# Gated delta-rule outputs transposed by VectorE blocks and a DRAM round trip instead of TensorE, with the MoBA gate scratch and queue waits adjusted

A Trainium2 kernel in Tile, reviewed for correctness before it was run.

## The reference

~~~python
import jax, jax.numpy as jnp
from jax import lax
import numpy as np
D_MODEL = 2048
BATCH = 1
SEQ = 256
DEPTH = 1
GDN_HEADS = 8
GDN_HEAD_DIM = 128
GDN_WIDTH = GDN_HEADS * GDN_HEAD_DIM
CONV_WIDTH = 4
GDN_CHUNK = 64
MOBA_HEADS = 8
MOBA_HEAD_DIM = 128
MOBA_WIDTH = MOBA_HEADS * MOBA_HEAD_DIM
MOBA_BLOCK = 256
MOBA_TOPK = 3
MOBA_QCHUNK = 128
NORM_EPS = 1e-6
NEG_INF = -1e30
SPLITS = (3 * GDN_WIDTH, GDN_WIDTH, GDN_HEADS, GDN_HEADS, 3 * MOBA_WIDTH, MOBA_WIDTH, D_MODEL, D_MODEL)
IN_WIDTH = 3 * GDN_WIDTH + GDN_WIDTH + 2 * GDN_HEADS + 3 * MOBA_WIDTH + MOBA_WIDTH + 2 * D_MODEL
kernel_name = "hybrid_gdn_moba_gated_merge"
def rms_norm(x, w):
    xf = x.astype(jnp.float32)
    y = xf * lax.rsqrt(jnp.mean(xf * xf, axis=-1, keepdims=True) + NORM_EPS)
    return (y * w.astype(jnp.float32)).astype(x.dtype)
def l2_normalize(x):
    return x * lax.rsqrt(jnp.sum(x * x, axis=-1, keepdims=True) + NORM_EPS)
def causal_depthwise_conv(x, w):
    K = w.shape[0]
    S = x.shape[1]
    xp = jnp.pad(x, ((0, 0), (K - 1, 0), (0, 0)))
    out = w[0] * xp[:, 0:S]
    for j in range(1, K):
        out = out + w[j] * xp[:, j:j + S]
    return out
def gated_delta_rule(q, k, v, beta, g):
    B, H, S, dk = q.shape
    dv = v.shape[-1]
    C = GDN_CHUNK
    N = S // C
    q = q * (dk ** -0.5)
    q = q.reshape(B, H, N, C, dk)
    k = k.reshape(B, H, N, C, dk)
    v = v.reshape(B, H, N, C, dv)
    beta = beta.reshape(B, H, N, C)
    g = jnp.cumsum(g.reshape(B, H, N, C), axis=-1)
    kb = k * beta[..., None]
    vb = v * beta[..., None]
    incl = jnp.tril(jnp.ones((C, C), dtype=bool))
    strict = jnp.tril(jnp.ones((C, C), dtype=bool), -1)
    decay = jnp.exp(jnp.where(incl, g[..., :, None] - g[..., None, :], NEG_INF))
    L = jnp.where(strict, jnp.einsum('bhnid,bhnjd->bhnij', kb, k) * decay, 0.0)
    eye = jnp.eye(C, dtype=jnp.float32)
    T = lax.linalg.triangular_solve(L + eye, jnp.broadcast_to(eye, L.shape), left_side=True, lower=True)
    u = jnp.einsum('bhnij,bhnje->bhnie', T, vb)
    w = jnp.einsum('bhnij,bhnjd->bhnid', T, kb * jnp.exp(g)[..., None])
    intra = jnp.where(incl, jnp.einsum('bhnid,bhnjd->bhnij', q, k) * decay, 0.0)
    qg = q * jnp.exp(g)[..., None]
    kdec = k * jnp.exp(g[..., -1:] - g)[..., None]
    g_last = jnp.exp(g[..., -1])
    xs = (jnp.moveaxis(qg, 2, 0), jnp.moveaxis(kdec, 2, 0), jnp.moveaxis(u, 2, 0),
          jnp.moveaxis(w, 2, 0), jnp.moveaxis(intra, 2, 0), jnp.moveaxis(g_last, 2, 0))
    def step(state, inp):
        qg_i, kd_i, u_i, w_i, a_i, gl_i = inp
        v_new = u_i - jnp.einsum('bhcd,bhde->bhce', w_i, state)
        o = jnp.einsum('bhcd,bhde->bhce', qg_i, state) + jnp.einsum('bhij,bhje->bhie', a_i, v_new)
        state = state * gl_i[..., None, None] + jnp.einsum('bhcd,bhce->bhde', kd_i, v_new)
        return state, o
    state0 = jnp.zeros((B, H, dk, dv), jnp.float32)
    _, o = lax.scan(step, state0, xs)
    return jnp.moveaxis(o, 0, 2).reshape(B, H, S, dv)
def moba_attention(q, k, v):
    B, S, H, d = q.shape
    NB = -(-S // MOBA_BLOCK)
    S_pad = NB * MOBA_BLOCK
    QC = MOBA_QCHUNK
    NQ = S // QC
    k_sel = min(MOBA_TOPK, NB)
    pad = ((0, 0), (0, S_pad - S), (0, 0), (0, 0))
    kp = jnp.pad(k, pad).reshape(B, NB, MOBA_BLOCK, H, d).transpose(0, 3, 1, 2, 4)
    vp = jnp.pad(v, pad).reshape(B, NB, MOBA_BLOCK, H, d).transpose(0, 3, 1, 2, 4)
    kmean = jnp.mean(kp.astype(jnp.float32), axis=3)
    qh = q.transpose(0, 2, 1, 3)
    gate = jnp.einsum('bhsd,bhnd->bhsn', qh.astype(jnp.float32), kmean)
    q_blk = jnp.arange(S) // MOBA_BLOCK
    fully_past = jnp.arange(NB)[None, :] < q_blk[:, None]
    gate = jnp.where(fully_past, gate, NEG_INF)
    _, idx = lax.top_k(gate, k_sel)
    q_steps = qh.reshape(B, H, NQ, QC, d).transpose(0, 2, 1, 3, 4).reshape(B * NQ, H, QC, d)
    idx_steps = idx.reshape(B, H, NQ, QC, k_sel).transpose(0, 2, 1, 3, 4).reshape(B * NQ, H, QC, k_sel)
    b_ids = jnp.repeat(jnp.arange(B, dtype=jnp.int32), NQ)
    c_ids = jnp.tile(jnp.arange(NQ, dtype=jnp.int32), B)
    scale = MOBA_HEAD_DIM ** -0.5
    hh = jnp.arange(H)[:, None, None]
    def step(args):
        qc, ic, b, c = args
        kb = kp[b]
        vb = vp[b]
        kg = kb[hh, ic]
        vg = vb[hh, ic]
        own = (c * QC) // MOBA_BLOCK
        ko = lax.dynamic_index_in_dim(kb, own, axis=1, keepdims=False)
        vo = lax.dynamic_index_in_dim(vb, own, axis=1, keepdims=False)
        s_past = jnp.einsum('hqd,hqjpd->hqjp', qc, kg, preferred_element_type=jnp.float32)
        s_past = s_past.reshape(H, QC, k_sel * MOBA_BLOCK)
        s_own = jnp.einsum('hqd,hpd->hqp', qc, ko, preferred_element_type=jnp.float32)
        t_abs = c * QC + jnp.arange(QC)
        slot_ok = jnp.arange(k_sel)[None, :] < (t_abs // MOBA_BLOCK)[:, None]
        slot_ok = jnp.broadcast_to(slot_ok[:, :, None], (QC, k_sel, MOBA_BLOCK)).reshape(QC, k_sel * MOBA_BLOCK)
        own_ok = (own * MOBA_BLOCK + jnp.arange(MOBA_BLOCK))[None, :] <= t_abs[:, None]
        mask = jnp.concatenate([slot_ok, own_ok], axis=-1)[None]
        s = jnp.concatenate([s_past, s_own], axis=-1) * scale
        p = jax.nn.softmax(jnp.where(mask, s, NEG_INF), axis=-1).astype(vg.dtype)
        p_past = p[..., :k_sel * MOBA_BLOCK].reshape(H, QC, k_sel, MOBA_BLOCK)
        p_own = p[..., k_sel * MOBA_BLOCK:]
        return (jnp.einsum('hqjp,hqjpd->hqd', p_past, vg)
                + jnp.einsum('hqp,hpd->hqd', p_own, vo))
    o = lax.map(step, (q_steps, idx_steps, b_ids, c_ids))
    return o.reshape(B, NQ, H, QC, d).transpose(0, 1, 3, 2, 4).reshape(B, S, H * d)
def hybrid_mixer(h, w_in, conv_w, a_log, dt_bias, gdn_norm_w, w_branch_a, w_branch_b, w_out):
    B, S, _ = h.shape
    proj = h @ w_in
    offsets = []
    acc = 0
    for n in SPLITS[:-1]:
        acc += n
        offsets.append(acc)
    gdn_qkv, gdn_z, gdn_b, gdn_a, moba_qkv, moba_z, gate_a, gate_b = jnp.split(proj, offsets, axis=-1)
    qkv = jax.nn.silu(causal_depthwise_conv(gdn_qkv, conv_w)).astype(jnp.float32)
    qa, ka, va = jnp.split(qkv, 3, axis=-1)
    to_heads = lambda t: t.reshape(B, S, GDN_HEADS, GDN_HEAD_DIM).transpose(0, 2, 1, 3)
    qa, ka, va = l2_normalize(to_heads(qa)), l2_normalize(to_heads(ka)), to_heads(va)
    beta = jax.nn.sigmoid(gdn_b.astype(jnp.float32)).transpose(0, 2, 1)
    g = (-jnp.exp(a_log.astype(jnp.float32))
         * jax.nn.softplus(gdn_a.astype(jnp.float32) + dt_bias.astype(jnp.float32))).transpose(0, 2, 1)
    oa = gated_delta_rule(qa, ka, va, beta, g).transpose(0, 2, 1, 3)
    oa = oa * lax.rsqrt(jnp.mean(oa * oa, axis=-1, keepdims=True) + NORM_EPS)
    za = gdn_z.astype(jnp.float32).reshape(B, S, GDN_HEADS, GDN_HEAD_DIM)
    oa = (oa * gdn_norm_w.astype(jnp.float32) * jax.nn.silu(za)).reshape(B, S, GDN_WIDTH).astype(h.dtype)
    u_a = oa @ w_branch_a
    qb, kb, vb = jnp.split(moba_qkv, 3, axis=-1)
    to_mh = lambda t: t.reshape(B, S, MOBA_HEADS, MOBA_HEAD_DIM)
    ob = moba_attention(to_mh(qb), to_mh(kb), to_mh(vb)).astype(h.dtype)
    ob = ob * jax.nn.silu(moba_z)
    u_b = ob @ w_branch_b
    merged = jax.nn.sigmoid(gate_a) * u_a + jax.nn.sigmoid(gate_b) * u_b
    return merged @ w_out
def setup_inputs(seed: int = 0) -> dict:
    key = jax.random.key(seed)
    ks = jax.random.split(key, 12)
    f32 = jnp.float32
    x = jax.random.normal(ks[0], (BATCH, SEQ, D_MODEL), f32)
    pre_norm_w = 1.0 + 0.05 * jax.random.normal(ks[1], (DEPTH, D_MODEL), f32)
    w_in = jax.random.normal(ks[2], (DEPTH, D_MODEL, IN_WIDTH), f32) * (D_MODEL ** -0.5)
    conv_w = jax.random.normal(ks[3], (DEPTH, CONV_WIDTH, 3 * GDN_WIDTH), f32) * (CONV_WIDTH ** -0.5)
    a_log = jnp.log(jax.random.uniform(ks[4], (DEPTH, GDN_HEADS), f32, minval=1.0, maxval=16.0))
    dt = jnp.exp(jax.random.uniform(ks[5], (DEPTH, GDN_HEADS), f32, minval=np.log(1e-3), maxval=np.log(1e-1)))
    dt_bias = dt + jnp.log(-jnp.expm1(-dt))
    gdn_norm_w = 1.0 + 0.05 * jax.random.normal(ks[6], (DEPTH, GDN_HEAD_DIM), f32)
    w_branch_a = jax.random.normal(ks[7], (DEPTH, GDN_WIDTH, D_MODEL), f32) * (GDN_WIDTH ** -0.5)
    w_branch_b = jax.random.normal(ks[8], (DEPTH, MOBA_WIDTH, D_MODEL), f32) * (MOBA_WIDTH ** -0.5)
    w_out = jax.random.normal(ks[9], (DEPTH, D_MODEL, D_MODEL), f32) * (D_MODEL ** -0.5)
    post_norm_w = 1.0 + 0.05 * jax.random.normal(ks[10], (DEPTH, D_MODEL), f32)
    return {"x": x, "pre_norm_w": pre_norm_w, "w_in": w_in, "conv_w": conv_w, "a_log": a_log,
            "dt_bias": dt_bias, "gdn_norm_w": gdn_norm_w, "w_branch_a": w_branch_a,
            "w_branch_b": w_branch_b, "w_out": w_out, "post_norm_w": post_norm_w}
def reference(x, pre_norm_w, w_in, conv_w, a_log, dt_bias, gdn_norm_w, w_branch_a, w_branch_b, w_out, post_norm_w):
    for l in range(DEPTH):
        h = rms_norm(x, pre_norm_w[l])
        y = hybrid_mixer(h, w_in[l], conv_w[l], a_log[l], dt_bias[l], gdn_norm_w[l],
                         w_branch_a[l], w_branch_b[l], w_out[l])
        x = x + rms_norm(y, post_norm_w[l])
    return x
_drawn_inputs = setup_inputs
def setup_inputs(seed=0):
    import zlib
    import numpy as np
    out = dict(_drawn_inputs(seed))
    spreads = {}
    factors = {}
    for name, (base, spread) in spreads.items():
        noise = np.random.default_rng([zlib.crc32(name.encode()), seed]).standard_normal(out[name].shape)
        drawn = base * np.exp(spread * noise) if base else spread * noise
        out[name] = __import__('jax').numpy.asarray(drawn.astype(out[name].dtype))
    for name, factor in factors.items():
        out[name] = (out[name] * factor).astype(out[name].dtype)
    return out
~~~

## The kernel before

This version passed the check below.

Parts that the change does not touch are left out, as marked.

~~~python
from contextlib import ExitStack
import concourse.bass as bass
import concourse.tile as tile
from concourse import mybir
from concourse.masks import make_identity
from concourse._compat import with_exitstack
F32 = mybir.dt.float32
F32R = mybir.dt.float32r
BF16 = mybir.dt.bfloat16
AF = mybir.ActivationFunctionType
ALU = mybir.AluOpType
AX = mybir.AxisListType
P = 128
EPS = 1e-6
NEG = -1e30
WARM = 2
WARM2 = 1
STATS = 1, 2, 4, 5
PG_WAIT = 3.5
PGT_WAIT = 1
D_WAIT = 6.5
SC_WAIT = 4
T_WAIT = (5, 4, 4, 4)
M_WAIT = 2
W_WAIT = 5
L_WAIT = 6
LC_WAIT = 5.5
INV = (0.56, 2)
SLOW = 8
V_WAIT1 = 3
V_WAIT2 = 6
SV_WAIT = 1
OS_WAIT = 3
A_WAIT1 = 1.5
A_WAIT2 = 1.5
A_WAIT3 = 5
A_WAIT4 = 1
G_WAIT = (4, 5)
ORDER = (
    "q0 mv0 zg0 q1 kq2 kq3 zg1 v0 v1 v2 ga0 zm0 zm1 mv1 v3 mk0 mk1 mk2 mk3 ga1 ga2 ua0 ua1"
).split()
class Halves:
    def __init__(self, *halves):
        self.halves = halves
    def __getitem__(self, i):
        p, k, *rest = i
        n = self.halves[0].shape[1]
        first = k.start if isinstance(k, slice) else k
        o = first // n * n
        k = slice(k.start - o, k.stop - o) if isinstance(k, slice) else k - o
        return self.halves[first // n][(p, k, *rest)]
class Queue:
    def __init__(self):
        self.items = []
        self.wait = 0.0
    def add(self, gen):
        self.items.append(gen)
    def tick(self):
        self.wait -= 0.5
        while self.items and self.wait <= 1e-6:
            try:
                self.wait += next(self.items[0])
            except StopIteration:
                self.items.pop(0)
        if not self.items:
            self.wait = 0.0
    def drain(self):
        while self.items:
            self.tick()
@with_exitstack
# ... lines 71 to 85 left out
):
    nc = tc.nc
    B, S, D = x.shape
    NT = S // P
    KT = D // P
    H = a_log.shape[1]
    HD = gdn_norm_w.shape[1]
    GW = H * HD
    NTAP = conv_w.shape[1]
    assert B == 1 and NT == 2 and HD == P and H == 8
    xf = x.rearrange("b s d -> (b s) d")
    of = out.rearrange("b s d -> (b s) d")
# ... lines 98 to 101 left out
    CQ, CK, CV, CZ = 0, GW, 2 * GW, 3 * GW
    CMQ = 4 * GW + 2 * H
    CMK, CMV, CMZ = CMQ + GW, CMQ + 2 * GW, CMQ + 3 * GW
    CGA = CMQ + 4 * GW
    CGB = CGA + D
    cst = ctx.enter_context(tc.tile_pool(name="cst", bufs=1))
    big = ctx.enter_context(tc.tile_pool(name="big", bufs=1))
    wraw = ctx.enter_context(tc.tile_pool(name="wraw", bufs=3))
    wspl = ctx.enter_context(tc.tile_pool(name="wspl", bufs=3))
    wk = ctx.enter_context(tc.tile_pool(name="wk", bufs=2))
    dram = ctx.enter_context(tc.tile_pool(name="dram", bufs=1, space=bass.MemoryType.DRAM))
    early = ExitStack()
    wf = early.enter_context(tc.tile_pool(name="wf", bufs=8))
    acc = ctx.enter_context(tc.tile_pool(name="acc", bufs=4, space=bass.MemoryType.PSUM))
    aux = ctx.enter_context(tc.tile_pool(name="aux", bufs=4, space=bass.MemoryType.PSUM))
    def acc_tile(name):
        return acc.tile([P, 512], F32, tag="acc", name=name)
    def aux_tile(name):
        return aux.tile([P, 512], F32, tag="aux", name=name)
    gq, vq, mq = Queue(), Queue(), Queue()
    aq, bq = Queue(), Queue()
    after = [0]
    extra = []
    held = []
    def tick():
        after[0] -= 0.5
        for q in (gq, vq, mq, *(() if held else (aq, bq)), *extra):
            q.tick()
    pin = tc.keep_in_program_order
    def mm(*args, **kwargs):
        return pin(nc.tensor.matmul(*args, **kwargs))
    def tr(*args):
        return pin(nc.tensor.transpose(*args))
    NCV = 3 * GW // P
    nba = 2 * H
    ZG = (0, 348, 696, GW + nba)
    ZW, ZBA = ZG[3] - ZG[2], GW - ZG[2]
    nrow = cst.tile([KT, P], F32, name="nrow")
    rawk = [big.tile([P, KT // 2, 512], F32, tag=f"g{i}", name=f"rawf_k{i}") for i in range(2)]
    ones = cst.tile([P, P], F32, name="ones")
    nc.vector.memset(ones, 1.0)
    warm = aux_tile("warm")
    for i in range(WARM):
        mm(warm[:, :P], ones, ones, start=True, stop=True)
    pfirst = [acc_tile(f"a_k0_{m}") for m in range(4)]
    zeros = rawk[1][:, KT // 2 - 1]
    nc.vector.memset(zeros, 0.0)
    mm(pfirst[0], ones, zeros, start=True, stop=False)
    nc.scalar.dma_start(rawk[0][:, 0, :P], w_in[:P, CK : CK + P])
    nc.scalar.dma_start(nrow, pre_norm_w.rearrange("o (k p) -> (o k) p", p=P))
    prow = big.tile([P, P], F32, tag="ga", name="prow")
    xall = big.tile([P, NT, D], F32, tag="u1", name="x")
    xs = [xall[:, t, :] for t in range(NT)]
    for c in range(KT // 2):
        for t in range(NT):
            cs = slice(c * 256, (c + 1) * 256)
            nc.sync.dma_start(xs[t][:, cs], xf[t * P : (t + 1) * P, cs])
        for k in range(2 * c, 2 * c + 2):
            c0 = 0 if k else P
            nc.sync.dma_start(rawk[k // 8][:, k % 8, c0:], w_in[k * P : (k + 1) * P, CK + c0 : CK + 512])
    ident = cst.tile([P, P], F32, name="ident")
    make_identity(nc, ident)
    rstd = cst.tile([P, NT], F32, name="rstd")
    epst = cst.tile([P, 1], F32, name="epst")
    nc.vector.memset(epst, EPS)
    pin(nc.scalar.copy(rstd, epst.to_broadcast([P, NT])))
    nc.vector.memset(prow, 0.0)
    nc.sync.dma_start(prow[0 : NTAP * NCV, :], conv_w.rearrange("o t (m p) -> (o t m) p", p=P))
    nc.sync.dma_start(prow[NTAP * NCV : NTAP * NCV + 1, :], gdn_norm_w)
    adrow = cst.tile([1, nba], F32, name="adrow")
    nc.sync.dma_start(adrow[:, :H], a_log)
    nc.sync.dma_start(adrow[:, H:], dt_bias)
    mask_t = cst.tile([P, P], F32, name="mask_t")
# ... lines 175 to 178 left out
    tri_u = cst.tile([P, P], F32, name="tri_u")
# ... lines 180 to 183 left out
    mask_m = cst.tile([P, 2 * P], F32, name="mask_m")
# ... lines 185 to 194 left out
    xps = [cst.tile([P, NTAP - 1 + S], F32, name=f"xp_{i}") for i in range(3)]
# ... lines 196 to 199 left out
    def split(raw, shape, name):
        splits[0] += 1
        pool = fourth[0] if fourth and splits[0] % 4 == 0 else wspl
        hi = pool.tile(shape, F32R, tag="hi", name=f"hi_{name}")
        lo = pool.tile(shape, F32R, tag="lo", name=f"lo_{name}")
        nc.scalar.copy(hi, raw)
        nc.vector.tensor_tensor(lo, raw, hi.bitcast(F32), op=ALU.subtract)
        return hi, lo
    ncol = cst.tile([P, KT], F32, name="ncol")
    hT = Halves(*(big.tile([P, KT // 2, 2 * S], F32R, tag=f"hT{i}", name=f"hT_{i}") for i in range(2)))
    ssx = cst.tile([P, NT, 4], F32, name="ssx")
    def turn(c):
        pts = [aux_tile(f"hTp_{c}_{i}") for i in range(1 if c else 2)]
        pts = [pts[0][:, :S], pts[-1][:, S:]]
        for k in range(2):
            for t in range(NT):
                f = (2 * c + k) * P
                tr(pts[k][:, t * P : (t + 1) * P], xs[t][:, f : f + P], ident)
        return pts
    def turned(c, pt):
        hi = wspl.tile([P, 2, 512], F32R, tag="hi", name=f"hi_k0_{c}")
        lo = wspl.tile([P, 2, 512], F32R, tag="lo", name=f"lo_k0_{c}")
        for i in range(2):
            k = 2 * c + i
            pr, raw = pt[i], rawk[k // 8][:, k % 8]
            begin = 0 if k else P
            if k == 0:
                pin(nc.scalar.copy(hi[:, i, :P], raw[:, :P]))
                pin(nc.vector.tensor_tensor(lo[:, i, :P], raw[:, :P], hi[:, i, :P].bitcast(F32), op=ALU.subtract))
            pin(nc.scalar.activation(hT[:, k, :S], pr, AF.Copy, scale=ncol[:, k : k + 1]))
            pin(nc.scalar.copy(hi[:, i, begin:], raw[:, begin:]))
            pin(
                nc.vector.scalar_tensor_tensor(
                    hT[:, k, S:], pr, ncol[:, k : k + 1], hT[:, k, :S].bitcast(F32), op0=ALU.mult, op1=ALU.subtract
                )
            )
            pin(
                nc.vector.tensor_tensor(
                    lo[:, i, begin:], raw[:, begin:], hi[:, i, begin:].bitcast(F32), op=ALU.subtract
                )
            )
            parts.append((hi[:, i], lo[:, i]))
    def stats(c):
        cs = slice(c * 512, (c + 1) * 512)
        for t in range(NT):
            j0 = wk.tile([P, 512], BF16, tag="jy", name=f"jx_{c}_{t}")
            if t == 0:
                pin(nc.scalar.activation(j0, xs[t][:, cs], AF.Square, accum_out=ssx[:, t, c : c + 1]))
            else:
                pin(
                    nc.vector.scalar_tensor_tensor(
# ... lines 251 to 253 left out
    nrstd = cst.tile([P, NT], F32, name="nrstd")
    qscale = cst.tile([P, NT], F32, name="qscale")
    dgs = [wf.tile([P, P], F32, tag="f256", name=f"dg_{t}") for t in range(NT)]
    def root():
        pin(nc.scalar.activation(rstd, rstd, AF.Sqrt, bias=epst, scale=1.0 / D))
    def factors():
        pin(nc.vector.reciprocal(rstd, rstd))
        pin(nc.vector.tensor_scalar_mul(nrstd, rstd, -1.0))
        pin(nc.vector.tensor_scalar_mul(qscale, rstd, float(HD) ** -0.5))
        for t in range(NT):
            pin(nc.vector.tensor_scalar_mul(dgs[t], ident, rstd[:, t : t + 1]))
    parts = []
    def first_products(k, part):
        for m in range(4):
            ms, pt = slice(m * P, (m + 1) * P), pfirst[m]
            if (k, m) == (0, 0):
                if part == 0:
# ... lines 271 to 274 left out
            elif part == 0:
                mm(pt, parts[k][0][:, ms], hT[:, k, :], start=(k == 0), stop=False)
            else:
                mm(pt[:, :S], parts[k][1][:, ms], hT[:, k, :S], start=False, stop=(k == KT - 1))
    pnc = aux_tile("pnc")
    tr(pnc[:, :KT], nrow, ident[:KT, :KT])
    pin(nc.vector.tensor_copy(ncol, pnc[:, :KT]))
    pt = turn(0)
    for i in range(WARM2):
        mm(warm[:, :P], ones, ones, start=True, stop=True)
    turned(0, pt)
    for c in range(KT // 2):
        for i, part in ((0, 0), (0, 1), (1, 0), (1, 1)):
            if (i, part) == ((1, 0), (0, 1), (0, 0), (0, 1))[min(c, 3)] and 2 * c + 2 < KT:
                if c < 3 or c % 2:
                    pts = [turn(c + 1 + j) for j in range(1 if c < 3 else 2)]
# ... lines 291 to 300 left out
    rrow = cst.tile([P, S], F32, name="rrow")
# ... lines 302 to 305 left out
    pcol = cst.tile([P, P], F32, name="pcol")
# ... lines 307 to 310 left out
    nad = cst.tile([P, nba], F32, name="nad")
    nc.vector.tensor_copy(nad, pcp[:, P : P + nba])
    na, dtb = nad[:, :H], nad[:, H:]
    def proj_t(col, name):
        pts = [acc_tile(f"a_{name}_{m}") for m in range(2)]
        for kb in range(2):
            raw = wraw.tile([P, 8, 256], F32, tag="raw", name=f"raw_{name}_{kb}")
# ... lines 318 to 333 left out
    def proj_n(w, col, stat, nk, name, width=512, bank=acc_tile):
        pts = [bank(f"a_{name}_{t}")[:, :width] for t in range(NT)]
        for kb in range(nk // 4):
            raw = wraw.tile([P, 4, width], F32, tag="raw", name=f"raw_{name}_{kb}")
# ... lines 338 to 350 left out
    beta = cst.tile([P, NT, H], F32, name="beta")
    gcol = cst.tile([P, NT, H], F32, name="gcol")
    gx = cst.tile([P, H], F32, name="gx")
    dec = big.tile([P, H, 3 * P], F32, tag="u1", name="dec")
# ... lines 355 to 357 left out
    def decays():
        pbt = [pt[:, ZBA:ZW] for pt in pzg]
        zz = cst.tile([P, NT, H], F32, name="zz")
        sp = cst.tile([P, NT, H], F32, name="sp")
# ... lines 362 to 391 left out
        grs = cst.tile([nba, P], F32, name="grs")
        nc.vector.tensor_copy(grs, pgt[0:nba, :P])
        g_d = dram.tile([nba, P], F32, name="g_d")
        nc.gpsimd.dma_start(g_d, grs)
        grow = big.tile([P, NT, H, P], F32, tag="z0", name="grow")
# ... lines 397 to 421 left out
        one = wk.tile([P, 2], F32, tag="mx", name="one")
        pin(nc.vector.memset(one, 1.0))
        identity.append(big.tile([P, 16, 64], F32, tag="tv", name="tv"))
# ... lines 425 to 440 left out
    def halves(pt, name):
        y = wf.tile([P, S], F32, tag="f256", name=f"y_{name}")
        nc.scalar.copy(y, pt[:, S:])
        nc.vector.tensor_tensor(y, pt[:, :S], y, op=ALU.add)
        return y
    def conv_silu(y, m, late=None):
        xp = xps[xpi[0] % 3]
        xpi[0] += 1
# ... lines 449 to 458 left out
    HG = H // 2
    gsl, gvt = [], []
    for g in range(2):
        gt = big.tile([P, HG * 6 * P + NT * HG * P], F32, tag=f"g{g}", name=f"gdn_{g}")
# ... lines 463 to 468 left out
    nrm = cst.tile([P, 2, NT, H], F32, name="nrm")
    ssk, ssq = nrm[:, 0], nrm[:, 1]
    cj = cst.tile([P, NT, H], F32, name="cj")
    sk = cst.tile([P, NT, H], F32, name="sk")
    ssoo = cst.tile([P, NT, H], F32, name="ssoo")
    fo = cst.tile([P, NT, H], F32, name="fo")
    l_d = dram.tile([4, H, 64, 64], F32, name="l_d")
    t_d = dram.tile([4, H, 64, 64], F32, name="t_d")
    sc_left = [H]
    def score_pair(h, kT, qT):
        kqs = []
        for m in range(2):
            kq = big.tile([P, 2, 2 * S], F32R, tag=("tt", "tw")[m], name=f"kq_{h + m}")
# ... lines 482 to 491 left out
        for m in range(2):
            for t in range(NT):
                i = 2 * m + t
                jq = wk.tile([P, P], BF16, tag="jq", name=f"jq_{h + m}_{t}")
# ... lines 496 to 506 left out
    def scores(h, kq):
# ... lines 508 to 513 left out
        jk = wk.tile([P, P], BF16, tag="jk", name=f"jk_{h}")
# ... lines 515 to 551 left out
    def zm_tile():
        assert not decaying
        return big.tile([P, H // 2, NT, 2 * P], F32, tag="z0", name="zm")
    z_tiles = {
        "zg": lazily(lambda: big.tile([P, NT, GW], F32, tag="z2", name="zg")),
# ... lines 557 to 590 left out
    def inverse():
        lc = big.tile([P, 64, 64], F32, tag="u1", name="lc")
        (tv,) = identity
        tw = big.tile([P, 16, 64], F32, tag="tw", name="tw")
        rows = [slice(16 * r, 16 * r + 16) for r in range(4)]
        yield 0.5
        for js in rows:
            nc.gpsimd.dma_start(lc[0:32, js], l_d.rearrange("b h j i -> (b h) j i")[:, js])
        def copy(r, g):
            pin(nc.scalar.copy(lc[32 * g : 32 * g + 32, rows[r]], lc[0:32, rows[r]]))
        yield LC_WAIT
# ... lines 602 to 625 left out
        for t, tag in enumerate(("tt", "tw")):
            tl = big.tile([P, H, P], F32, tag=tag, name=f"inv_{t}")
# ... lines 628 to 634 left out
        tmp = big.tile([P, NT, H, 64], F32, tag="tv", name="tmp")
        def blocks(name):
            pts = [aux_tile(f"{name}_{t}") for t in range(NT)]
            return [pt.rearrange("p (h c) -> p h c", h=H) for pt in pts]
# ... lines 639 to 656 left out
    def moved(blocks, back, name, writer=nc.gpsimd):
        n = blocks.shape[1] // 4
        d = dram.tile([4, P, n], F32, name=f"{name}_d")
        pin(writer.dma_start(d.rearrange("i (r j) x -> (i r) (j x)", j=4), blocks))
        pin(nc.gpsimd.dma_start(back.rearrange("p (i x) -> p i x", i=4), d.rearrange("i k x -> k i x")))
    def v_tok(h, vTs):
        yield V_WAIT1
        tl = big.tile([P, 2, 4 * P], F32, tag="tt", name=f"vx_{h}")
# ... lines 665 to 691 left out
    ga_ = big.tile([P, D // 512, NT, 512], F32, tag="ga", name="ga")
# ... lines 693 to 695 left out
    def free_tile(shape, dtype, tag, name):
        gq.drain()
        return big.tile(shape, dtype, tag=tag, name=name)
# ... lines 699 to 750 left out
    def load(w, h, c, name):
        raw = wraw.tile([P, 4, 512], F32, tag="raw", name=f"raw_{name}{c}_{h}")
        nc.sync.dma_start(raw, w[h * 512 : (h + 1) * 512, c * 512 : (c + 1) * 512].rearrange("(k p) c -> p k c", p=P))
        return raw
    def seven(quarter, s_, tq, w, c, banks, name, fill=lambda i: None, done=lambda b: None):
        c11, c12, c21, c22 = banks
        s5 = tq[0][:, 0]
# ... lines 758 to 764 left out
        product([s_[1]], tq[1], [c21], [False], f"{name}p6")
        dq.add(steps(lambda: nc.scalar.copy(s5, c12), lambda: nc.vector.tensor_tensor(c12, s5, c21, op=ALU.subtract)))
        nc.gpsimd.dma_start(tq[1], block(w, c, 1, 0), accum_op=ALU.add)
        fill(1)
        dq.drain()
        product([quarter(0, 1)], load(w, 1, c, name), [c11], [False], f"{name}p2")
        product([s_[2]], tq[2], [c21], [False], f"{name}p7")
        dq.add(steps(lambda: nc.vector.tensor_tensor(c22, s5, c21, op=ALU.subtract), lambda: done(c11)))
        fill(2)
        product([s_[3]], load(w, 1, c + 1, name), [c12], [False], f"{name}p3")
        dq.drain()
        dq.add(steps(lambda: done(c12), lambda: done(c22)))
# ... lines 777 to 779 left out
    dq = Queue()
    extra.append(dq)
    def steps(*fs):
        for f in fs:
# ... lines 784 to 788 left out
    def branch_pair(i):
        c = 2 * i
        while not oas:
            sq.tick()
            gq.tick()
        if i:
            bq.drain()
        if not fourth:
            aq.drain()
            early.close()
            fourth.append(ctx.enter_context(tc.tile_pool(name="wx", bufs=1)))
# ... lines 800 to 805 left out
        def beside(j):
            if j == 3:
                if i == 0:
                    z = [z_tile(k, "ua2") for k in range(3)]
                    prepare(z, wa, 2, (0, 1, 2))
                else:
                    gb23 = gb_tile()[:, 2:4].rearrange("p c t n -> p (c t) n")
                    prepare((gb23, z_tile(0, "ub"), z_tile(2, "ub")), wb, 0, (0, 2, 1))
# ... lines 814 to 817 left out
    def gate_beside(n, g, col):
        quarter = quarters(hT)
        pts = [aux_tile(f"a_{n}{g}_{t}") for t in range(NT)]
        def gate(h):
            raw = load(w_in[:, col : col + D], h, g, n)
            product([quarter(0, h), quarter(1, h)], raw, pts, [h == 0] * 2, f"{n}{g}_{h}")
            if h == 3:
                for t in range(NT):
                    nc.scalar.activation(gate_place(n, g, t), pts[t], AF.Sigmoid, scale=rstd[:, t : t + 1])
        return gate
    def z_tile(i, name):
        return big.tile([P, 4, 512], F32, tag=f"z{i}", name=f"tq_{name}_{i}")
    iq = Queue()
    extra.append(iq)
    ob_sums = []
    def sum_tiles(name):
        tls = [big.tile([P, 2, 4, P], F32R, tag=tg, name=f"{name}_{tg}") for tg in ("tt", "tw", "tv")]
        last = [wk.tile([P, 4, P], F32R, tag="s", name=f"{name}4_{p}") for p in ("hi", "lo")]
        return [tl[:, 0] for tl in tls] + last[:1], [tl[:, 1] for tl in tls] + last[1:]
    def input_sums():
        hi, lo = sum_tiles("obs")
        l = big.tile([P, 4, 4, P], F32, tag="z1", name="obs_f")
        l = [l[:, i] for i in range(4)]
# ... lines 841 to 844 left out
        def less(o, a, b):
            nc.vector.tensor_tensor(l[o], l[a], l[b], op=ALU.subtract)
        def part(i):
            nc.scalar.copy(hi[i], l[i])
            nc.vector.tensor_tensor(lo[i], l[i], hi[i].bitcast(F32), op=ALU.subtract)
        yield 2
        whole(2, 1, 0)
# ... lines 852 to 867 left out
        part(3)
        ob_sums.extend(zip(hi, lo))
    def solve():
        oT = big.tile([P, H, 2 * S], F32R, tag="u1", name="oaT")
        oaT[0] = oT
        def step(t, which):
            for g in range(2):
                ps = aux_tile(f"sv_{t}_{which}_{g}")
                p3 = ps.rearrange("p (h e) -> p h e", e=P)
                for hh in range(4):
                    h = g * 4 + hh
                    o_ = slice(hh * P, (hh + 1) * P)
                    w = inv[t][:, h, :] if which == 0 else sl(h)[:, P : 2 * P]
                    mm(ps[:, o_], w, vt(0 if which else t, h), start=True, stop=True)
                if which == 0:
                    nc.scalar.copy(gvt[g][:, t], p3)
                else:
                    nc.vector.tensor_tensor(gvt[g][:, 1], gvt[g][:, 1], p3, op=ALU.subtract)
        def normed(t, oz):
            pso = [aux_tile(f"so_{t}_{g}") for g in range(2)]
            for g, ps in enumerate(pso):
                for hh in range(4):
                    h = g * 4 + hh
                    o_ = slice(hh * P, (hh + 1) * P)
                    if t == 0:
                        mm(ps[:, o_], sl(h)[:, 2 * P : 3 * P], vt(0, h), start=True, stop=True)
                    else:
                        mm(ps[:, o_], sl(h)[:, 3 * P : 4 * P], vt(0, h), start=True, stop=False)
                        mm(ps[:, o_], sl(h)[:, 5 * P : 6 * P], vt(1, h), start=False, stop=True)
            for g, ps in enumerate(pso):
                for hh in range(4):
                    h = g * 4 + hh
                    jq = wk.tile([P, P], BF16, tag="jq", name=f"jo_{t}_{h}")
                    nc.scalar.activation(
                        jq, ps[:, hh * P : (hh + 1) * P], AF.Square, accum_out=ssoo[:, t, h : h + 1]
                    )
                yield 0.5
# ... lines 905 to 908 left out
                fo[:, t, :], ssoo[:, t, :], 1.0 / P, fo[:, t, :], op0=ALU.mult, op1=ALU.add
            )
            nc.scalar.activation(fo[:, t, :], fo[:, t, :], AF.Sqrt)
            nc.vector.reciprocal(fo[:, t, :], fo[:, t, :])
            for g in range(2):
                for hh in range(4):
                    h = g * 4 + hh
                    nc.vector.scalar_tensor_tensor(
                        oz[:, g, hh, :],
                        pso[g][:, hh * P : (hh + 1) * P],
                        fo[:, t, h : h + 1],
                        zg()[:, t, h * P : (h + 1) * P],
                        op0=ALU.mult,
                        op1=ALU.mult,
                    )
                yield 0.5
        gn = pcol[:, NTAP * NCV : NTAP * NCV + 1]
        def halved(hi, lo, p3):
            nc.scalar.activation(hi, p3, AF.Copy, scale=gn)
            nc.vector.scalar_tensor_tensor(lo, p3, gn, hi.bitcast(F32), op0=ALU.mult, op1=ALU.subtract)
        def turned_outputs(ozs):
            a = {}
            for t in (1, 0):
                for g in range(2):
                    pt = aux_tile(f"ot_{t}_{g}")
                    for hh in range(4):
                        tr(pt[:, hh * P : (hh + 1) * P], ozs[t][:, g, hh, :], ident)
                    a[t, g] = pt.rearrange("p (h n) -> p h n", n=P)
            for t in (1, 0):
                for g in range(2):
                    ks = slice(4 * g, 4 * g + 4)
                    halved(oT[:, ks, t * P : (t + 1) * P], oT[:, ks, S + t * P : S + (t + 1) * P], a[t, g])
                yield 1
            oa_f = big.tile([P, 2, 4, P], F32, tag="tv", name="oa_f")
            x, y = (oa_f[:, i] for i in range(2))
            nc.scalar.copy(x, a[1, 1])
            nc.vector.tensor_tensor(a[1, 1], a[1, 0], x, op=ALU.subtract)
            nc.scalar.copy(y, a[0, 0])
            nc.vector.tensor_tensor(a[0, 0], a[1, 1], y, op=ALU.subtract)
            nc.scalar.copy(x, a[0, 0])
            yield 1
            nc.vector.tensor_tensor(a[0, 1], a[0, 1], x, op=ALU.add)
            nc.vector.tensor_tensor(a[1, 0], y, a[1, 0], op=ALU.subtract)
            yield 1
            sums = [None] * 4
            for i, o, tag in ((0, (1, 1), "tt"), (1, (0, 0), "tw"), (3, (0, 1), None), (2, (1, 0), "tv")):
                if tag:
                    tl = big.tile([P, 2, 4, P], F32R, tag=tag, name=f"oas_{i}")
                    sums[i] = tl[:, 0], tl[:, 1]
                else:
                    sums[i] = [wk.tile([P, 4, P], F32R, tag="s", name=f"oas_{i}_{n}") for n in ("hi", "lo")]
                halved(*sums[i], a[o])
                yield 1
            oas.extend(sums)
        while vq.items or v_left[0]:
            yield 1
        for t, which in ((0, 0), (0, 1), (1, 0)):
            step(t, which)
            yield SV_WAIT
        ozs = [big.tile([P, 2, HG, P], F32, tag=tg, name=f"oz_{t}") for t, tg in enumerate(("tv", "tw"))]
        for t in range(NT):
            yield from normed(t, ozs[t])
        obs.append(big.tile([P, H, 2 * S], F32R, tag="g0", name="obT"))
        tg = big.tile([P, 2, 4, 512], F32, tag="g1", name="tq_g")
        tz = big.tile([P, 4, 512], F32, tag="z2", name="tq_z")
        tq = tg[:, 0], tg[:, 1], tz
        prepare(tq, wa, 0, (0, 2, 1))
        yield OS_WAIT
        while attended[0] < H:
            yield 0.5
        held.append(True)
        yield from turned_outputs(ozs)
        held.pop()
    mv = big.tile([P, NT, GW], F32, tag="z1", name="mv")
    def attention_values(c):
        pts = proj_n(w_in, CMV + c * 512, hT, KT, f"mv{c}")
        for t in range(NT):
            nc.scalar.activation(mv[:, t, c * 512 : (c + 1) * 512], pts[t], AF.Copy, scale=rstd[:, t : t + 1])
    attended = [0]
    def attend(h, qTs, kTs):
        yield A_WAIT1
        ss, mxs, sms = [], [], []
        for m in range(2):
            qT, kT = qTs[m], kTs[m]
            ps = aux_tile(f"ms_{h + m}")
            mm(ps[:, 0:P], qT[:, :P], kT[:, :P], start=True, stop=True)
            mm(ps[:, P : 3 * P], qT[:, P:], kT, start=True, stop=True)
            s = wk.tile([P, 3 * P], F32, tag="s", name=f"s_{h + m}")
            mx = wk.tile([P, 2], F32, tag="mx", name=f"mx_{h + m}")
            sm = wk.tile([P, 2], F32, tag="sm", name=f"sm_{h + m}")
            nc.vector.scalar_tensor_tensor(
# ... lines 1000 to 1003 left out
            )
            nc.vector.tensor_reduce(mx[:, 0:1], s[:, 0:P], axis=AX.X, op=ALU.max, negate=True)
            nc.vector.tensor_reduce(mx[:, 1:2], s[:, P:], axis=AX.X, op=ALU.max, negate=True)
            nc.scalar.activation(s[:, 0:P], s[:, 0:P], AF.Exp, bias=mx[:, 0:1], accum_out=sm[:, 0:1])
            nc.scalar.activation(s[:, P:], s[:, P:], AF.Exp, bias=mx[:, 1:2], accum_out=sm[:, 1:2])
# ... lines 1009 to 1012 left out
        for s, sm in zip(ss, sms):
            nc.scalar.activation(s[:, 0:P], s[:, 0:P], AF.Copy, scale=sm[:, 0:1])
            nc.scalar.activation(s[:, P:], s[:, P:], AF.Copy, scale=sm[:, 1:2])
        yield 0.5
        blocks = spare[:, : 6 * P]
        to = blocks.rearrange("p (i m b r) -> p m b i r", i=4, m=2, b=3)
        for m in range(2):
            pin(nc.vector.transpose(to[:, m], ss[m].rearrange("p (b c i) -> p b i c", b=3, i=4)))
        back = wk.tile([P, 6 * P], F32, tag="pT", bufs=1, name=f"pT_{h}")
        moved(blocks, back, f"pT_{h}", nc.scalar)
        pT = back.rearrange("p (j m b r) -> p m b j r", j=4, m=2, b=3)
        attended[0] += 2
        yield A_WAIT3
        gate = zm()[:, h // 2].rearrange("p t x -> p (t x)").rearrange("p (j m t r) -> p m t j r", j=4, m=2, t=NT)
        for m in range(2):
            po = aux_tile(f"po_{h + m}")
            hc = slice((h + m) * P, (h + m + 1) * P)
            mm(po[:, :S], mv[:, 0, hc], pT[:, m, 0:2], start=True, stop=False)
            mm(po[:, P:S], mv[:, 1, hc], pT[:, m, 2], start=False, stop=True)
            nc.vector.tensor_tensor(
                gate[:, m], po[:, :S].rearrange("p (t j r) -> p t j r", t=NT, j=4), gate[:, m], op=ALU.mult
            )
        bq.add(split_attention(h, gate))
    def split_attention(h, om):
        yield A_WAIT4
        while not obs:
            yield 0.5
        obT = obs[0]
        for m in range(2):
            hi, lo = (obT[:, h + m, c0 : c0 + S].rearrange("p (t j r) -> p t j r", t=NT, j=4) for c0 in (0, S))
            nc.scalar.copy(hi, om[:, m])
            nc.vector.tensor_tensor(lo, om[:, m], hi.bitcast(F32), op=ALU.subtract)
        yield 0.5
    zq = Queue()
    extra.append(zq)
    def turned_gate(p):
        yield G_WAIT[p > 0]
        blocks = ga_[:, 2, p % 2]
        to = blocks.rearrange("p (i m t r) -> p t m i r", i=4, m=2, t=NT)
        x = zm()[:, p]
        for t in range(NT):
            pin(nc.vector.transpose(to[:, t], x[:, t].rearrange("p (m c i) -> p m i c", m=2, i=4)))
        moved(blocks, x.rearrange("p t x -> p (t x)"), f"zm_{p}")
    def attention(p):
        h = 2 * p
        pq = proj_t(CMQ + h * P, f"mq{h}")
        qTs = [halves(pq[m], f"mq{h + m}") for m in range(2)]
        pk = proj_t(CMK + h * P, f"mk{h}")
        kTs = [halves(pk[m], f"mk{h + m}") for m in range(2)]
        for m in range(2):
            nc.vector.tensor_tensor(kTs[m], kTs[m], rrow, op=ALU.mult)
        aq.add(attend(h, qTs, kTs))
    merged = []
    wq = Queue()
    extra.append(wq)
    def weighted(c, pb, wait=1):
        yield wait
# ... lines 1070 to 1078 left out
    for m in range(4):
        kTs[m // 2].append(halves(pfirst[m], f"k{m}"))
    pzg = proj_n(w_in, CZ + ZG[2], hT, KT, "zg2", ZW, aux_tile)
    late.append(lambda: silu_out("zg", ZG[2], GW, pzg))
    gq.add(decays())
    for m in range(4):
        conv_silu(kTs[m // 2][m % 2], H + m, late)
    for blk in ORDER:
# ... lines 1087 to 1100 left out
        elif n == "ua":
            branch_pair(c)
        else:
            sigmoid_gate(n, {"ga": CGA, "gb": CGB}[n], c)
    gq.drain()
    def ready(cond):
        while not cond():
            for q in (dq, sq, iq, wq, mq):
                q.tick()
    sigmoid_gate("gb", CGB, 1)
# ... lines 1111 to 1123 left out
    mT = [big.tile([P, KT // 2, 2 * S], F32R, tag="u1", name="mT_0")]
    SH, SL = sum_tiles("sum")
# ... lines 1126 to 1129 left out
    def merge(c):
        while c not in merged:
            yield 0.5
        yield M_WAIT
        p3s = []
        for t in range(NT):
            pt = aux_tile(f"mt_{c}_{t}")
            for q in range(4):
                tr(pt[:, q * P : (q + 1) * P], ga(c, t)[:, q * P : (q + 1) * P], ident)
            p3s.append(pt.rearrange("p (k n) -> p k n", n=P))
        for t, p3 in enumerate(p3s):
            ks = slice(4 * (c % 2), 4 * (c % 2) + 4)
            hi = mT[c // 2][:, ks, t * P : (t + 1) * P]
            lo = mT[c // 2][:, ks, S + t * P : S + (t + 1) * P]
            nc.scalar.copy(hi, p3)
            nc.vector.tensor_tensor(lo, p3, hi.bitcast(F32), op=ALU.subtract)
            if c == 0:
                nc.scalar.copy(sf[t], p3)
            yield 0.5
        turned_blocks.append(c)
        if c == 1:
            nc.vector.tensor_tensor(sf[2], sf[1], p3s[1], op=ALU.subtract)
            yield 0.5
            nc.vector.tensor_tensor(sf[3], sf[2], sf[0], op=ALU.subtract)
            yield 0.5
            nc.vector.tensor_tensor(sf[1], sf[0], sf[1], op=ALU.subtract)
            yield 0.5
            nc.vector.tensor_tensor(sf[0], p3s[0], sf[3], op=ALU.add)
            for i, j in enumerate((2, 3, 1, 0)):
                yield 1
                nc.scalar.copy(SH[i], sf[j])
                nc.vector.tensor_tensor(SL[i], sf[j], SH[i].bitcast(F32), op=ALU.subtract)
            y_sums.extend(zip(SH, SL))
    for c in range(2):
        mq.add(merge(c))
    branch(2)
    sigmoid_gate("gb", CGB, 3)
    root = wk.tile([P, 1], F32, tag="rstd", name="root")
    pin(nc.scalar.activation(root, epst, AF.Sqrt))
    while not merged[1:]:
        wq.tick()
    mT.append(big.tile([P, KT // 2, 2 * S], F32R, tag="hT0", name="mT_1"))
    mq.add(merge(2))
    first_half, second_half = quarters(mT[0]), quarters(mT[1])
    banks = [acc_tile(f"a_y0_{n}") for n in ("11", "12", "21", "22")]
    pb = [aux_tile(f"a_ub3_{t}") for t in range(NT)]
    def beside_first(i):
        if i < 2:
            product([ob(0, i), ob(1, i)], load(wb, i, 3, "ub"), pb, [i == 0] * 2, f"ub3_{i}")
        if i == 1:
            wq.add(weighted(3, pb))
            mq.add(merge(3))
            spare = big.tile([P, 2, 4, 512], F32, tag="hT1", name="tq_y2")
            ga01 = ga_[:, 0:2].rearrange("p c t n -> p (c t) n")
            tq_next.extend((spare[:, 0], ga01, spare[:, 1]))
            fetch(tq_next, wo, 2, (0, 2, 1))
    tq_next = []
    seven(first_half, y_sums, tqs[-1], wo, 0, banks, "y", fill=beside_first)
    postw = big.tile([P, D], F32, tag="z2", name="postw")
    nc.gpsimd.dma_start(postw, post_norm_w.broadcast_to([P, D]))
    yw = [big.tile([P, D], F32, tag=f"z{1 - t}", name=f"yw_{t}") for t in range(NT)]
    ssy_ = cst.tile([P, NT, 4], F32, name="ssy")
    ssy = [ssy_[:, t] for t in range(NT)]
    def weigh(c, t, pt, i=None, c0=0, width=512):
        jy = wk.tile([P, 512], BF16, tag="jy", name=f"jy_{c}_{t}_{c0}")[:, :width]
        cs = slice(c * 512 + c0, c * 512 + c0 + width)
        i = c if i is None else i
        pin(nc.scalar.activation(jy, pt, AF.Square, accum_out=ssy[t][:, i : i + 1]))
        pin(nc.vector.tensor_tensor(yw[t][:, cs], pt, postw[:, cs], op=ALU.mult))
    def so_far(t, first=None):
        rb = wk.tile([P, 2], F32, tag="mx", name=f"rb_{t}_{first is None}")[:, 0:1]
        if first is None:
            pin(nc.vector.tensor_reduce(rb, ssy[t][:, 0:3], axis=AX.X, op=ALU.add))
            pin(nc.vector.tensor_scalar(rb, rb, 1.0 / D, EPS, op0=ALU.mult, op1=ALU.add))
        else:
            pin(nc.vector.scalar_tensor_tensor(rb, ssy[t][:, 0:1], 1.0 / D, first, op0=ALU.mult, op1=ALU.add))
        return rb
    def finish(t, rb):
        rs = wk.tile([P, 1], F32, tag="rstd", name=f"rs_{t}")
        pin(nc.scalar.activation(rs, ssy[t][:, 3:4], AF.Sqrt, bias=rb, scale=1.0 / D))
        pin(nc.vector.reciprocal(rs, rs))
        begin = 0
# ... lines 1212 to 1225 left out
    def last_parts(kb):
        raw = load(wo, kb, 3, "y")
        tl = big.tile([P, 2, 2, 2, 512], F32R, tag=("g0", "hT1")[kb - 2], name=f"keep_{kb}")
# ... lines 1229 to 1250 left out
    hx = big.tile([P, NT, D], F32, tag="u1", name="hx")
# ... lines 1252 to 1279 left out
_INS = ["x", "pre_norm_w", "w_in", "conv_w", "a_log", "dt_bias", "gdn_norm_w", "w_branch_a", "w_branch_b", "w_out", "post_norm_w"]
_OUTS = [((1, 256, 2048), "float32")]
def kernel(**inputs):
# ... lines 1283 to 1289 left out
    for name in _INS:
        a = _np.ascontiguousarray(inputs[name])
        arrays[f"in_{name}_dram"] = a
        args.append(nc.dram_tensor(f"in_{name}_dram", a.shape, _mybir.dt.from_np(a.dtype), kind="ExternalInput").ap())
    for i, (shape, dtype) in enumerate(_OUTS):
        dt = _mybir.dt.from_np(_np.dtype(dtype))
        args.append(nc.dram_tensor(f"out_{i}_dram", shape, dt, kind="ExternalOutput").ap())
# ... lines 1297 to 1302 left out
~~~

## The change

The normalised GDN outputs `oz_0` and `oz_1` are turned from token-major to channel-major without TensorE or PSUM. VectorE transposes 32×32 blocks, and `moved` reorders the blocks through a DRAM tile into the still unused gate areas `ga_[:, 1]` and `ga_[:, 2]`. The norm weight is applied once per token tile. The hi/lo halves and the seven-product sums are then formed from SBUF in place. As `turned_outputs` holds no PSUM bank across yields any more, `held` goes away; only the last sum waits for attention to finish, and the fourth gate transpose moves to `spare`.

~~~diff
--- before.py
+++ after.py
@@ -34,9 +34,9 @@
 A_WAIT1 = 1.5
 A_WAIT2 = 1.5
 A_WAIT3 = 5
 A_WAIT4 = 1
-G_WAIT = (4, 5)
+G_WAIT = (4, 5, 5, 7)
 ORDER = (
     "q0 mv0 zg0 q1 kq2 kq3 zg1 v0 v1 v2 ga0 zm0 zm1 mv1 v3 mk0 mk1 mk2 mk3 ga1 ga2 ua0 ua1"
 ).split()
 class Halves:
@@ -121,12 +121,11 @@
     gq, vq, mq = Queue(), Queue(), Queue()
     aq, bq = Queue(), Queue()
     after = [0]
     extra = []
-    held = []
     def tick():
         after[0] -= 0.5
-        for q in (gq, vq, mq, *(() if held else (aq, bq)), *extra):
+        for q in (gq, vq, mq, aq, bq, *extra):
             q.tick()
     pin = tc.keep_in_program_order
     def mm(*args, **kwargs):
         return pin(nc.tensor.matmul(*args, **kwargs))
@@ -923,36 +922,41 @@
                     )
                 yield 0.5
         gn = pcol[:, NTAP * NCV : NTAP * NCV + 1]
         def halved(hi, lo, p3):
-            nc.scalar.activation(hi, p3, AF.Copy, scale=gn)
-            nc.vector.scalar_tensor_tensor(lo, p3, gn, hi.bitcast(F32), op0=ALU.mult, op1=ALU.subtract)
-        def turned_outputs(ozs):
+            hi, lo = (x.rearrange("p h (i y) -> p h i y", i=4) for x in (hi, lo))
+            nc.scalar.copy(hi, p3)
+            nc.vector.tensor_tensor(lo, p3, hi.bitcast(F32), op=ALU.subtract)
+        backs = [ga_[:, 1 + t].rearrange("p t n -> p (t n)") for t in range(NT)]
+        def turned(t, oz):
+            blocks = big.tile([P, H * P], F32, tag=("tt", "tv")[t], name=f"ot_{t}")
+            to = blocks.rearrange("p (j h y) -> p j h y", j=4, h=H)
+            for g in range(2):
+                hs = slice(g * HG, (g + 1) * HG)
+                pin(nc.vector.transpose(to[:, :, hs], oz[:, g].rearrange("p h (r j) -> p j h r", j=4)))
+            moved(blocks, backs[t], f"ot_{t}", nc.scalar)
+        def turned_outputs():
             a = {}
-            for t in (1, 0):
+            for t in range(NT):
+                nc.scalar.activation(backs[t], backs[t], AF.Copy, scale=gn)
+                whole_t = backs[t].rearrange("p (i h y) -> p h i y", i=4, h=H)
                 for g in range(2):
-                    pt = aux_tile(f"ot_{t}_{g}")
-                    for hh in range(4):
-                        tr(pt[:, hh * P : (hh + 1) * P], ozs[t][:, g, hh, :], ident)
-                    a[t, g] = pt.rearrange("p (h n) -> p h n", n=P)
-            for t in (1, 0):
+                    a[t, g] = whole_t[:, g * HG : (g + 1) * HG]
+            for t in range(NT):
                 for g in range(2):
                     ks = slice(4 * g, 4 * g + 4)
                     halved(oT[:, ks, t * P : (t + 1) * P], oT[:, ks, S + t * P : S + (t + 1) * P], a[t, g])
-                yield 1
-            oa_f = big.tile([P, 2, 4, P], F32, tag="tv", name="oa_f")
-            x, y = (oa_f[:, i] for i in range(2))
-            nc.scalar.copy(x, a[1, 1])
-            nc.vector.tensor_tensor(a[1, 1], a[1, 0], x, op=ALU.subtract)
-            nc.scalar.copy(y, a[0, 0])
-            nc.vector.tensor_tensor(a[0, 0], a[1, 1], y, op=ALU.subtract)
-            nc.scalar.copy(x, a[0, 0])
+                    yield 0.5
+            nc.vector.tensor_tensor(a[1, 1], a[1, 0], a[1, 1], op=ALU.subtract)
+            nc.vector.tensor_tensor(a[1, 0], a[0, 0], a[1, 0], op=ALU.subtract)
             yield 1
-            nc.vector.tensor_tensor(a[0, 1], a[0, 1], x, op=ALU.add)
-            nc.vector.tensor_tensor(a[1, 0], y, a[1, 0], op=ALU.subtract)
+            nc.vector.tensor_tensor(a[0, 0], a[1, 1], a[0, 0], op=ALU.subtract)
+            nc.vector.tensor_tensor(a[0, 1], a[0, 1], a[0, 0], op=ALU.add)
             yield 1
             sums = [None] * 4
-            for i, o, tag in ((0, (1, 1), "tt"), (1, (0, 0), "tw"), (3, (0, 1), None), (2, (1, 0), "tv")):
+            for i, o, tag in ((0, (1, 1), "tt"), (1, (0, 0), "tw"), (2, (1, 0), "tv"), (3, (0, 1), None)):
+                while not tag and attended[0] < H:
+                    yield 0.5
                 if tag:
                     tl = big.tile([P, 2, 4, P], F32R, tag=tag, name=f"oas_{i}")
                     sums[i] = tl[:, 0], tl[:, 1]
                 else:
@@ -967,19 +971,16 @@
             yield SV_WAIT
         ozs = [big.tile([P, 2, HG, P], F32, tag=tg, name=f"oz_{t}") for t, tg in enumerate(("tv", "tw"))]
         for t in range(NT):
             yield from normed(t, ozs[t])
+            turned(t, ozs[t])
         obs.append(big.tile([P, H, 2 * S], F32R, tag="g0", name="obT"))
         tg = big.tile([P, 2, 4, 512], F32, tag="g1", name="tq_g")
         tz = big.tile([P, 4, 512], F32, tag="z2", name="tq_z")
         tq = tg[:, 0], tg[:, 1], tz
         prepare(tq, wa, 0, (0, 2, 1))
         yield OS_WAIT
-        while attended[0] < H:
-            yield 0.5
-        held.append(True)
-        yield from turned_outputs(ozs)
-        held.pop()
+        yield from turned_outputs()
     mv = big.tile([P, NT, GW], F32, tag="z1", name="mv")
     def attention_values(c):
         pts = proj_n(w_in, CMV + c * 512, hT, KT, f"mv{c}")
         for t in range(NT):
@@ -1045,10 +1046,10 @@
         yield 0.5
     zq = Queue()
     extra.append(zq)
     def turned_gate(p):
-        yield G_WAIT[p > 0]
-        blocks = ga_[:, 2, p % 2]
+        yield G_WAIT[p]
+        blocks = ga_[:, 2, p % 2] if p < 3 else spare[:, : 4 * P]
         to = blocks.rearrange("p (i m t r) -> p t m i r", i=4, m=2, t=NT)
         x = zm()[:, p]
         for t in range(NT):
             pin(nc.vector.transpose(to[:, t], x[:, t].rearrange("p (m c i) -> p m i c", m=2, i=4)))
~~~

## The check

The check is the build for the chip, then a run in the instruction-level simulator with its race detector on. The run must end, and the outputs must be finite and agree with the reference within bounds. The ways it can end:

A. it passes
B. a data race: two accesses to the same memory (SBUF, PSUM or DRAM) that nothing orders, a PSUM bank conflict among them
C. a semaphore race: a wait that different increments can meet, or an increment or clear that is not ordered with a wait and can change what the wait sees
D. deadlock or hang: instructions wait on each other for ever, whether the build finds the cycle, the simulator stops, or the run times out
E. NaN or inf turns up in an output or on the way
F. wrong values: finite, but they differ from the reference by more than the check allows
G. a read of memory that was never written or still holds another tile's data, or an access out of bounds
H. the build refuses the kernel: no space, an operand or instruction that the hardware rules do not allow, or a check of the builder such as low-precision accumulation
I. the chip stops the program with an error

## The review, before the run

**Layout.** The transpose gives `blocks[32i+r, j*256+h*32+y] = oz[32i+y, h, 4r+j]`.

In `moved`, n = 1024/4 = 256. The DRAM view `"i (r j) x -> (i r) (j x)"` is fully contiguous, so `back[4r+j, i*256+x] = blocks[32i+r, j*256+x]`. With k = 4r+j this is `back[k, (i h y)] = oz[32i+y, h, k]`.

`whole_t` reads it as `"p (i h y) -> p h i y"`, and `halved` splits its output as `"p h (i y)"`. Token order and head order agree. The partition is the head channel, so `scale=gn` is the right per-partition operand.

**Sums.** The old code gave a11' = a10−a11, a00' = a11'−a00, a01' = a01+a00' and a10' = a00−a10. The new order computes a11' while a10 is still original, then a10' while a00 is original, then a00', then a01'. The results match. The weight is now applied before the sums, which is linear. Indices 0 to 3 still map to the same blocks.

**Slots with `bufs=1`.**
- `tt`: `inv_0` is last read in `step(0, 0)`, then `ot_0`, then `oas_0`.
- `tv`: `oz_0` is read by `turned(0)`, then `ot_1`, then `oas_2`.
- `tw`: `inv_1`, `oz_1`, `oas_1`.

Each new first write follows the last access of the previous tile in program order. `v_tok` also uses `tt`, but `while vq.items or v_left[0]` keeps it ahead. `ot_0` and `ot_1` are 4 KiB per partition, the same as the existing users, so no tag grows.

**`wk` tag `s`.** `oas_3` takes both slots only after `while not tag and attended[0] < H`. `attend` raises `attended` after the last reads of its score tiles. `branch_pair` ticks only `sq` and `gq` while waiting for `oas`, but the old code had the same attended condition there.

**PSUM.** Four `aux` banks are no longer held across yields, so removing `held` cannot starve `attend`. `normed` allocates as before.

**Least trusted: `backs` in `ga_[:, 1 + t]`.** These areas stay live across yields. Tile orders the accesses but cannot object if another writer overwrites them in program order. The tick lines are hidden, so the counts below are estimates, with about 8 units per 512-column projection.
- `ga1` and `ga2` write chunks 1 and 2, presumably when their projections end. `turned(1)` falls about 25 units after `v3`, near the start of `mk3`. Sums 0 to 2 are finished within `ga1`.
- `a[0, 1]` in chunk 1 lives until `attended` reaches 8. That is about 1.5+1.5+0.5 units into `ga1`, some 4 units before its sigmoid. Putting sum 3 last makes chunk 2 free early.
- `turned_gate` uses `ga_[:, 2, p % 2]`. If its queue starts as late as `v3`, the runs fall at about 4, 13, 21 and 31 units. Run 2 precedes `turned(1)`; run 3 would follow it, and run 3 is the one moved to `spare`. If the queue starts at `zm1`, all four are earlier.
- `spare` is presumably chunk 3. Both `turned_gate(3)` and `attend` fill it and issue its outgoing DMA without a yield between, so neither use loses data.

**DMA and races.** The ScalarE DMA write of `d` and the GpSimd DMA read go through a Tile DRAM tile, the pattern `attend` already uses. The skill page "DMA: Bandwidth & Descriptors" says a queue alone does not order a read after a write; Tile's semaphore does that here.

**Rules.** The transpose operands have three free dimensions ending in runs of 32, like the existing ones. `tensor_tensor` with `[P,4,4,32]` views has three free dimensions, as in `split_attention`. All starts are at partition 0. hi and lo are still written as F32R. `turned` shadows an outer function only inside `solve`. No shown line still uses `held`.

**Initialisation.** Every element of `blocks` and `backs` is written before it is read: 2 groups × 4 × 4 × 32 = 1024 columns.

A 82%, B 2%, C 1%, D 3%, E 1%, F 7%, G 1%, H 3%, I 0%

Forecast: A

## The result

The version passed the check.

## An earlier try

An earlier version of this change deadlocked:

~~~text
DeadlockException: Deadlock detected!
Tile tq_y2_6149 (needed by I-6150, InstDMACopy from kernel.py::719) is waiting for a slot of tag 'hT1' of pool 'big' (bufs=1); all of that tag's slots are held by hT_1_167.
Tile tq_ua2_1_4875 (needed by I-4878, InstDMACopy from kernel.py::719) is waiting for a slot of tag 'z1' of pool 'big' (bufs=1); all of that tag's slots are held by mv_478.
Tile tq_ua2_0_4874 (needed by I-4877, InstDMACopy from kernel.py::719) is waiting for a slot of tag 'z0' of pool 'big' (bufs=1); all of that tag's slots are held by zm_2662.
Tile tq_ua2_2_4876 (needed by I-4879, InstDMACopy from kernel.py::719) is waiting for a slot of tag 'z2' of pool 'big' (bufs=1); all of that tag's slots are held by tq_z_4063.
Tile gb_5184 (needed by I-5187, InstDMACopy from kernel.py::719) is waiting for a slot of tag 'g1' of pool 'big' (bufs=1); all of that tag's slots are held by tq_g_4062.
Tile s_6_4356 (needed by I-4359, InstTensorScalarPtr from kernel.py::997) is waiting for a slot of tag 's' of pool 'wk' (bufs=2); all of that tag's slots are held by oas_3_hi_4349, oas_3_lo_4350.
[cut]
~~~

From that version to this one:

~~~diff
--- before.py
+++ after.py
@@ -947,19 +947,21 @@
                     halved(oT[:, ks, t * P : (t + 1) * P], oT[:, ks, S + t * P : S + (t + 1) * P], a[t, g])
                     yield 0.5
             nc.vector.tensor_tensor(a[1, 1], a[1, 0], a[1, 1], op=ALU.subtract)
             nc.vector.tensor_tensor(a[1, 0], a[0, 0], a[1, 0], op=ALU.subtract)
             yield 1
             nc.vector.tensor_tensor(a[0, 0], a[1, 1], a[0, 0], op=ALU.subtract)
             nc.vector.tensor_tensor(a[0, 1], a[0, 1], a[0, 0], op=ALU.add)
             yield 1
             sums = [None] * 4
-            for i, o, tag in ((0, (1, 1), "tt"), (1, (0, 0), "tw"), (3, (0, 1), None), (2, (1, 0), "tv")):
+            for i, o, tag in ((0, (1, 1), "tt"), (1, (0, 0), "tw"), (2, (1, 0), "tv"), (3, (0, 1), None)):
+                while not tag and attended[0] < H:
+                    yield 0.5
                 if tag:
                     tl = big.tile([P, 2, 4, P], F32R, tag=tag, name=f"oas_{i}")
                     sums[i] = tl[:, 0], tl[:, 1]
                 else:
                     sums[i] = [wk.tile([P, 4, P], F32R, tag="s", name=f"oas_{i}_{n}") for n in ("hi", "lo")]
                 halved(*sums[i], a[o])
                 yield 1
             oas.extend(sums)
         while vq.items or v_left[0]:
@@ -977,18 +979,19 @@
         tq = tg[:, 0], tg[:, 1], tz
         prepare(tq, wa, 0, (0, 2, 1))
         yield OS_WAIT
         yield from turned_outputs()
     mv = big.tile([P, NT, GW], F32, tag="z1", name="mv")
     def attention_values(c):
         pts = proj_n(w_in, CMV + c * 512, hT, KT, f"mv{c}")
         for t in range(NT):
             nc.scalar.activation(mv[:, t, c * 512 : (c + 1) * 512], pts[t], AF.Copy, scale=rstd[:, t : t + 1])
+    attended = [0]
     def attend(h, qTs, kTs):
         yield A_WAIT1
         ss, mxs, sms = [], [], []
         for m in range(2):
             qT, kT = qTs[m], kTs[m]
             ps = aux_tile(f"ms_{h + m}")
             mm(ps[:, 0:P], qT[:, :P], kT[:, :P], start=True, stop=True)
             mm(ps[:, P : 3 * P], qT[:, P:], kT, start=True, stop=True)
             s = wk.tile([P, 3 * P], F32, tag="s", name=f"s_{h + m}")
@@ -1013,18 +1016,19 @@
             nc.scalar.activation(s[:, P:], s[:, P:], AF.Copy, scale=sm[:, 1:2])
         yield 0.5
         blocks = spare[:, : 6 * P]
         to = blocks.rearrange("p (i m b r) -> p m b i r", i=4, m=2, b=3)
         for m in range(2):
             pin(nc.vector.transpose(to[:, m], ss[m].rearrange("p (b c i) -> p b i c", b=3, i=4)))
         back = wk.tile([P, 6 * P], F32, tag="pT", bufs=1, name=f"pT_{h}")
         moved(blocks, back, f"pT_{h}", nc.scalar)
         pT = back.rearrange("p (j m b r) -> p m b j r", j=4, m=2, b=3)
+        attended[0] += 2
         yield A_WAIT3
         gate = zm()[:, h // 2].rearrange("p t x -> p (t x)").rearrange("p (j m t r) -> p m t j r", j=4, m=2, t=NT)
         for m in range(2):
             po = aux_tile(f"po_{h + m}")
             hc = slice((h + m) * P, (h + m + 1) * P)
             mm(po[:, :S], mv[:, 0, hc], pT[:, m, 0:2], start=True, stop=False)
             mm(po[:, P:S], mv[:, 1, hc], pT[:, m, 2], start=False, stop=True)
             nc.vector.tensor_tensor(
                 gate[:, m], po[:, :S].rearrange("p (t j r) -> p t j r", t=NT, j=4), gate[:, m], op=ALU.mult
~~~

## Which parts matter

Each of these was run through the same check:

- the change without its part at lines 38 to 38 (from `G_WAIT = (4, 5)`) of the kernel before: was refused by the build ("IndexError: tuple index out of range /   line 331, in proj_t: tick() /   line 128, in tick: q.tick()")
- the change without its part at lines 125 to 128 (from `held = []`) of the kernel before: passed the check
- the change without its part at lines 927 to 937 (from `nc.scalar.activation(hi, p3, AF.Copy, scale=gn)`) of the kernel before: was refused by the build ("AssertionError: activation partition size mismatch: AP[0] has 128 partitions, AP[1] has 2 partitions /   line 128, in tick: q.tick() /   line 62, in tick: self.wait += next(self.items[0])")

## Why

**The `s` slots.** The earlier try decides this part. The pool `wk` gives the tag `s` two slots, and that tag is shared by the score tiles of `attend` and by `oas_3_hi` and `oas_3_lo`. In that try nothing held `oas_3` back, and the counter `attended` was missing altogether.

The tile numbers give the code order: `oas_3_hi_4349` and `oas_3_lo_4350` come before `s_6_4356`. Since `h = 2 * p`, `s_6` belongs to the attention call with `p = 3`, at `m = 0`. The waiter is therefore the later tile in code order, and the holders are the earlier ones.

The holders are freed by their last reader. In the printed lines that is `product([s_[3]], ...)` in `seven`. The call of `seven` in `branch_pair` is among the lines left out, but every line of `branch_pair` up to `aq.drain()` is printed, so the call stands after it. So the `po_6` matmuls stand before it in the code, and `mm` keeps TensorE in program order. The body of `product` is left out; if it uses `mm`, the cycle closes. The product stands behind `po_6`, which needs `pT_6`, which needs `s_6`, which needs a slot that `oas_3` keeps until the product has run.

This version emits `oas_3` only after `while not tag and attended[0] < H`. Each `attend` adds 2 after its transposes have read both score tiles, so four calls give 8 = `H`. When `oas_3` asks for its slots, every score tile has already been written and read in code order, and none of that depends on `oas_3`.

**Slots of `big`.** `ot_0` takes `tt` from `inv_0`, which is last read in `step(0, 0)`. `ot_1` takes `tv` from `oz_0`, whose last read is `turned(0, ...)`. Giving `ot_0` the tag `tv` would have made it wait for the tile that it reads (not run).

**Layout.** In `moved`, n is 1024 / 4 = 256. The block transpose followed by the DRAM view puts `oz[32i+y, h, k]` at `backs[t][k, i*256 + h*32 + y]`. `whole_t` reads it back as `"p (i h y) -> p h i y"`. Swapping `h` and `i` inside the brackets would keep every shape and give wrong numbers (not run).

**In-place sums.** `a[1, 1]` is formed while `a[1, 0]` is original, and `a[1, 0]` while `a[0, 0]` is original. `oT` is filled before either. `gn` is applied once to `backs[t]` and no longer in `halved`; keeping both would apply it twice (not run).

**Borrowed gate areas.** `backs[1]` covers all of `ga_[:, 2]`, so a fourth gate transpose in `ga_[:, 2, 1]` could overwrite it in program order, and Tile would not object. `turned_gate` sends `p = 3` to `spare` instead.

**Runs with a part left out.** These show less than they seem to.
- Restoring `held` passed, but nothing appends to it any more, so the program is the same.
- Without the new `G_WAIT` the build stops on `G_WAIT[p]` at `p = 2`. The value 7, the one wait that differs from what `G_WAIT[p > 0]` gave, is not tested by it.
- Without the inner `turned`, the call reaches the outer `turned(c, pt)`. There `pt[0]` has 2 partitions against the 128 of `hT[:, k, :S]`, which fits the message. That run says nothing about the layout.

**Not settled.** How much slack the waits leave before `ga1` and `ga2` overwrite `backs` is not shown. The pass shows only that the emitted order works with these numbers. Whether swapping sums 2 and 3 was needed beside the wait is also open.

## On a chip

The new path has a GpSimd DMA read of DRAM that a ScalarE DMA has just written, and the Trainium skill's page "DMA: Bandwidth & Descriptors" says that only the first DMA's full completion count orders such a pair. The race detector accepted the waits that Tile placed, but nothing shown ran on a chip, and no timing is shown.

## The review in hindsight

The forecast was right. The step that decided it was "`oas_3` takes both slots only after `while not tag and attended[0] < H`", joined with the observation that `attend` raises the counter after the last reads of its score tiles. The earlier try shows that this was a place where the change could fail.

The review could have said more on one point. It named `backs` in `ga_` as the place of least trust, which is fair because the lines that settle it are left out, and treated the `s` slots briefly, without saying what would follow if the wait were missing. Two slots of `s`, the `aq.drain()` in `branch_pair`, the reader `product([s_[3]], ...)` and pinned matmuls were all printed; if `product` uses `mm` and `oas_3` comes before `s_6` in code order, they give the cycle before any run. The tick estimates for `ga_` rest on lines left out above. The pass agrees with their outcome but does not confirm the counts.

It noticed that the inner `turned` shadows an outer function. The run without the inner one stopped in a way that fits a call to the outer one.

## What to carry to other kernels

When a long-lived tile shares a tag with short-lived working tiles, find its last reader and ask whether anything before that reader still needs a slot of the tag. If so, and the tag has too few slots for both, write the long-lived tile first after the last working tile, as the wait on `attended` does here, or give it another tag. When a run with a part left out passes or fails, check what program it really built before drawing on it: an unused list or a shadowed name can make the run say little.
